# A change to a kernel

A Trainium2 kernel in raw Bass. Each change is traced through the code before it is run; then its result is given, and at the end why.

## The inputs

From the reference program:

~~~python
D_MODEL = 1024
BATCH = 1
SEQ = 512
DEPTH = 2
GRID_W = 64
CTX_LEN = 256
HEAD_DIM = 64
GROUP_W = D_MODEL // 4
N_HEADS = GROUP_W // HEAD_DIM
N_KV_HEADS = N_HEADS // 2
GQ = N_HEADS // N_KV_HEADS
KV_W = N_KV_HEADS * HEAD_DIM
IN_W = 5 * GROUP_W + 2 * (GROUP_W + 2 * KV_W)
SHORT_CONV = 3
CONF_CONV = 31
WINDOW = 128
Q_BLOCK = 128
N_EXPERTS = 16
EXPERT_FF = D_MODEL
CAPACITY_FACTOR = 2
ROPE_THETA = 10000.0
EPS = 1e-6
DEPTH_2 = 1
GDN_HEADS = 4
GDN_HEAD_DIM = 128
GDN_WIDTH = GDN_HEADS * GDN_HEAD_DIM
CONV_WIDTH = 4
CHUNK = 64
SWA_HEADS = 8
SWA_HEAD_DIM = 64
SWA_WIDTH = SWA_HEADS * SWA_HEAD_DIM
DILATED_CONFIGS = ((128, 1), (512, 4), (2048, 16))
BAND_BLOCK = 128
MIX_WIDTH = GDN_WIDTH + SWA_WIDTH
IN_SIZES = (3 * GDN_WIDTH, GDN_WIDTH, GDN_HEADS, GDN_HEADS, SWA_WIDTH, SWA_WIDTH, SWA_WIDTH)
IN_COLS = sum(IN_SIZES)
IN_SPLITS = tuple(int(c) for c in np.cumsum(IN_SIZES)[:-1])
D_FF = 2816
FFN_CONV_WIDTH = 3
RMS_EPS = 1e-6
L2_EPS = 1e-6
def setup_inputs(seed=0):
    out = dict(first_inputs(seed))
    for name, value in second_inputs(seed + 1).items():
        if name != "x":
            out[name + "_2"] = value
    return out
def setup_inputs(seed=0):
    import zlib
    import numpy as np
    out = dict(_drawn_inputs(seed))
    spreads = {}
    factors = {'ada_b': 2.932,
     'norm1_g': 6.313,
     'norm2_g': 6.537,
     'conv_b_b': 64.0,
     'conv_ln_g': 200.0,
     'conv_ln_b': 200.0,
     'sink': 8.0,
     'q_norm_g': 57.565,
     'k_norm_g': 179.969,
     'final_g': 4.461,
     'ln1_2': 3.564,
     'gdn_norm_2': 6.349,
     'ln2_2': 11.122,
     'ln_f_2': 21.485}
    for name, (base, spread) in spreads.items():
        noise = np.random.default_rng([zlib.crc32(name.encode()), seed]).standard_normal(out[name].shape)
        drawn = base * np.exp(spread * noise) if base else spread * noise
        out[name] = __import__('jax').numpy.asarray(drawn.astype(out[name].dtype))
    for name, factor in factors.items():
        out[name] = (out[name] * factor).astype(out[name].dtype)
    return out
~~~

## The kernel

This version passes the check below. Parts that the changes do not touch are left out, as marked.

~~~python
import numpy as np
import concourse.bass as bass
from concourse import mybir
from contextlib import ExitStack
F32 = mybir.dt.float32
F32R = mybir.dt.float32r
U32 = mybir.dt.uint32
ALU = mybir.AluOpType
ACT = mybir.ActivationFunctionType
AX = mybir.AxisListType
D = 1024
NRING = 3
# ... lines 13 to 21 left out
V_LN1, V_LN2, V_CQ, V_FC = V_L + 2 * V_LN, V_L + 2 * V_LN + 8, V_L + 2 * V_LN + 16, V_L + 2 * V_LN + 64
NVEC = V_FC + 66
R_GDN, R_SINK, R_QK = 0, 128, 136
# ... lines 25 to 30 stand in the diff
        self.sem, self.n, self.at, self.sure = sem, 0, {}, False
    def __call__(self, *names):
        self.n += 1
        for name in names:
            name = name if isinstance(name, tuple) else (name,)
            assert self.at.get(name, self.n) == self.n, name
            self.at[name] = self.n
        return 1
    def __getitem__(self, name):
        name = name if isinstance(name, tuple) else (name,)
        return self.at[name] if self.sure else self.at.get(name, 1)
# ... lines 42 to 49 left out
class Ring:
    def __init__(self, slots, freed):
        self.slots, self.freed, self.i = slots, freed, -1
    def take(self, *free):
        self.i += 1
        k, before = self.slots[self.i % len(self.slots)], {}
# ... lines 56 to 59 left out
        return k, [(done.sem, n) for done, n in before.items()]
# ... lines 61 to 69 left out
def weight_steps():
    loads, steps, laid = [], [], {}
    def add(name, lead, row, nk, col, w, mode):
        if mode == "f":
            halves = [(0, 8, c, min(256, w - c)) for c in range(0, w, 256)]
        else:
            halves = [(k, min(4, nk - k), 0, w) for k in range(0, nk, 4)]
        for k0, nj, c0, cw in halves:
            ld = dict(name=name, lead=lead, row=row + 128 * k0, col=col + c0, nj=nj, cw=cw, at=laid.get(name, 0),
                      steps=[], slots=(0, 1, 2))
            laid[name] = ld["at"] + 128 * nj * cw
            loads.append(ld)
            if mode == "raw":
                parts = [(None, k0, nj, 0)]
            elif mode == "f":
                parts = [((slice(0, 8), slice(c, min(c + 128, cw))), 0, 8, c0 + c) for c in range(0, cw, 128)]
            else:
                parts = [((slice(j, j + 2), slice(0, cw)), k0 + j, 2, 0) for j in range(0, nj, 2)]
            for part, kk, n, cc in parts:
                st = dict(i=len(steps), load=len(loads) - 1, raw=mode == "raw", part=part, k0=kk, n=n, c0=cc)
                ld["steps"].append(st)
                steps.append(st)
# ... lines 92 to 95 left out
    for l in range(2):
        first, start = len(loads), len(steps)
        for c0, cw in ((768, 512), (0, 512), (512, 256)):
# ... lines 99 to 118 left out
        if l == 1:
            for ld in loads[first + 1:wide]:
                ld["slots"] = (0, 1, 2, 3)
        for ld in loads[wide:]:
            ld["slots"] = (7, 8, 9, 4, 5, 6, 10, 0, 1, 2, 3) if l else (4, 5, 6, 8, 3, 12, 13, 9, 11, 1, 2, 0)
        for ld in loads[wide - (4 if l else 3):]:
            ld["expert"] = True
        if l == 0:
            last = len(loads)
            ada(1, LATE)
            for ld in loads[last:]:
# ... lines 130 to 136 stand in the diff
    add("w_in2", (), 0, 8, 1536, 512, "k")
    third, mix = len(loads), len(steps)
    for half in (0, 512):
        for k0 in (512, 0) if half == 0 else (0, 512):
            add("w_out2", (), k0, 4, half, 512, "k")
    for r0, r1 in FFN:
        for c0 in range(r0, r1, 512):
            for wt in ("w_gate2", "w_up2"):
                add(wt, (), 0, 8, c0, min(512, r1 - c0), "f")
        for half in (0, 512):
            add("w_down2", (), r0, (r1 - r0) // 128, half, 512, "k")
    for ld in loads[third:]:
        ld["slots"] = (0, 1, 2, 3)
    for st in steps[mix:mix + LOOK + 1]:
# ... lines 151 to 154 left out
    for ld in loads:
# ... lines 156 to 159 left out
        ld.update(slot=k, n=count[k], before=last.get(k), after=split if k in (4, 5, 6, 10) else None)
# ... lines 161 to 165 left out
        for st in ld["steps"]:
# ... lines 167 to 173 left out
    next(ld for ld in loads if ld["slot"] == NRING)["rows"] = True
    next(ld for ld in loads if ld["slot"] == NRING and ld["lead"][0])["sums"] = True
    next(ld for ld in loads[third:] if ld["slot"] == NRING)["scratch"] = True
# ... lines 177 to 198 left out
def attention_plan(l, need_ctx):
    T = 6
    items = [(m, t, h) for m in range(2) for t in range(T if need_ctx else 4) for h in (0, 2, 1, 3)]
    parts = [0, 1] if need_ctx else [0]
    units = [(0, u) for u in range(4, 12)] + [(1, u) for u in EARLY] if need_ctx else []
    plan, keys, now = [], [], [0]
# ... lines 205 to 316 left out
def experts_plan(need_ctx):
    T = 6 if need_ctx else 4
    plan, late, work = [], [], []
# ... lines 320 to 431 left out
def second_plan():
    plan = []
    later = [("col", n, c) for n in ("qb", "kb") for c in range(4)] + [("tok", n, k) for n in ("vb", "z") for k in (0, 2, 4, 6)]
    units = (4, 5, 6, 7, 0, 1, 2, 3)
    for k, piece in enumerate(later):
        if 0 < k <= 8:
            plan.append(("sum", k - 1, units[k - 1]))
        if k < 8:
            plan.append(("square", k, units[k], units[k - 2]))
        plan.append(piece)
# ... lines 442 to 448 stand in the diff
            plan += [("turn", k - 5, 4), ("values", k - 5)]
        if k == 9:
            plan.append(("eg",))
# ... lines 452 to 483 left out
            plan.append(chunks.pop(0))
    assert not chunks
# ... lines 486 to 492 stand in the diff
        def sem(name):
            return es.enter_context(nc.semaphore(name))
# ... lines 495 to 497 left out
        RT_W = sb("ROUTER", 128, 2, 8, 32)
        X = sb("X", 128, 6, D)
        RING = sb("RING", 128, NRING, 2048)
        with nc.sbuf_tensor("WHL", [128, 2, NQ, 1024], F32R) as WHL:
            WH, WL = WHL[:, 0, :, :], WHL[:, 1, :, :]
# ... lines 503 to 506 left out
        SM = sb("SM", 128, 512)
# ... lines 508 to 513 left out
        with nc.sbuf_tensor("AS", [128, 15360], F32R) as AS:
# ... lines 515 to 529 left out
        rows_in, mask_in, bias_in = sem("rows_in"), sem("mask_in"), [sem(f"bias_in{i}") for i in range(2)]
        weights_in = [sem(f"weights_in{i}") for i in range(NRING + 11)]
        P, A, V, G = Done(pe), Done(act), Done(dve), Done(pool)
        N_CONSTS = 16 * 3
        def ar(off, *dims):
            return shaped(AR, off, dims)
        def rf(off, *dims):
            return shaped(RF, off, dims)
        def asp(off, *dims):
            return shaped(AS, off, dims)
# ... lines 540 to 546 stand in the diff
            return weights_at[ld["name"]][ld["at"]:ld["at"] + 128 * n].rearrange("(p n) -> p n", n=n)
        def landing(ld):
            if ld["slot"] < NRING:
# ... lines 550 to 554 left out
            else:
                b = (rf(8192, 2048), rf(10240, 2048), ar(4096, 2048), rf(6144, 2048), ar(2048, 2048),
# ... lines 557 to 560 left out
        def halves(st):
            nj, cw = st["n"], st["part"][1].stop - st["part"][1].start
            h, lo = WH[:, st["q"], 0:nj * cw], WL[:, st["q"], 0:nj * cw]
            return h.rearrange("p (j n) -> p j n", j=nj), lo.rearrange("p (j n) -> p j n", j=nj)
        where = {}
        def held(*key):
            k = where.get(key, (0,))
            return PS[:, 512 * k[0]:512 * k[-1] + 512]
# ... lines 569 to 628 left out
        GX, GC = ar(0, 1024), ar(1024, 1024)[0:64, :]
# ... lines 630 to 632 left out
        CD, CE = [rf(8704, 512), rf(9216, 512)], [rf(9728, 512), ar(10688, 512)]
        HTH2, HTL2 = rr(0, 8, 512), rr(4096, 8, 512)
        XG, HN2, JUNK = ar(0, 4, 1024), ar(4096, 4, 1024), [ar(8192 + 1024 * t, 1024) for t in range(4)]
        KTOK, VTOK = ar(0, 4, 4, 128), ar(2048, 4, 4, 128)
        C = ar(4096, 12, 512)
# ... lines 638 to 646 stand in the diff
        BIAS = [ar(14336, 512), ar(14848, 512)]
        UU, TT_, AT, AQ = rf(0, 4, 512), rf(2048, 4, 512), rf(4096, 4, 512), rf(6144, 4, 512)
        WS = [XS[:, 512 * i:512 * i + 512] for i in range(4)]
        CMS = [CON[:, C_ROPE:C_ROPE + 512], TM0, TM1, ROW[:, R_QK:R_QK + 512]]
        AZ, RESET = TM0[0:4, :], TM1[0:4, :]
        SQ = [CMS[0], CMS[3]]
        BC, GCC, EG, KDC = (SM[:, 16 * i:16 * i + 16] for i in (8, 9, 10, 11))
        DL = SM[:, 192:208].rearrange("p (h t) -> p h t", t=4)
        RW, NWT = ar(8192, 4, 4, 128), ar(6144, 4, 512)
# ... lines 656 to 670 left out
        def sync(e):
# ... lines 672 to 675 left out
            for ld in loads:
                if "consts" in ld:
                    e.dma_start(CON[:, C_MP:NCONST], consts[:, C_MP:NCONST]).then_inc(consts_in, 16)
                    e.dma_start(ROW[:, :], rows.to_broadcast([128, NROW])).then_inc(consts_in, 16)
                    e.dma_start(SM[0:4, 500:502], heads).then_inc(consts_in, 16)
                if "router" in ld:
                    for l in range(2):
                        e.dma_start(RT_W[:, l, :, :], router[l].rearrange("(j p) e -> p j e", p=128)).then_inc(router_in, 16)
# ... lines 684 to 699 left out
                if ld["before"] is not None:
                    for st in ld["before"]["steps"]:
                        if st["raw"]:
                            e.wait_ge(pe, P["w", st["i"]])
                        elif st["pool"]:
                            e.wait_ge(pool, G["lo", st["i"]])
                        else:
                            e.wait_ge(dve, V["lo", st["i"]])
# ... lines 708 to 723 left out
        def tensor(e):
            todo, freed = iter(steps), {}
            every = Ring([(i,) for i in range(8)], freed)
            def bank(ring, key, *free):
                k, before = ring.take(*free)
                for s, n in before:
                    e.wait_ge(s, n)
                where[key] = k
                return held(*key)
            def weights():
# ... lines 734 to 738 left out
                if st["pool"]:
                    e.wait_ge(pool, G["lo", st["i"]])
                else:
                    e.wait_ge(dve, V["lo", st["i"]])
# ... lines 743 to 780 left out
            def project(l, need_ctx):
# ... lines 782 to 785 left out
                for f, s, t0, n in order:
                    if f not in got:
                        got[f] = weights()
                    st, h, lo = got[f]
# ... lines 790 to 808 left out
                for m in range(2):
                    for t in range(6):
                        where["pm", l, m, t] = None
                    for _ in range(4):
                        st, h, lo = weights()
# ... lines 814 to 840 left out
            def turn_keys(ring, l, m, t, need_ctx):
# ... lines 842 to 844 left out
                if m:
                    e.wait_ge(pool, G["rt", l, m, t])
# ... lines 847 to 857 left out
            def attend(l, need_ctx):
# ... lines 859 to 864 left out
                for what, *k in plans[l][0]:
# ... lines 866 to 920 left out
                    elif what == "values":
# ... lines 922 to 924 left out
                        at = [blocks_of(l, i - 1 + r, m, t) for r in range(2)]
# ... lines 926 to 946 left out
            def route(l, need_ctx):
                T = 6 if need_ctx else 4
# ... lines 949 to 1094 left out
            def columns(names, fresh=None, ring=every):
                for c, name in enumerate(names):
                    st, h, lo = weights()
# ... lines 1098 to 1154 left out
            def between():
                flow, rule = Ring([(i,) for i in range(4)], freed), Ring([(i,) for i in range(4, 8)], freed)
                mix_steps = {}
                for what, *k in plan2:
# ... lines 1159 to 1184 left out
                    elif what == "scalars":
                        o = bank(rule, ("scalars",), (V, ("scalars",)))
                        e.wait_ge(dve, V["g",])
                        turned(o, 4, [BR[:, z] for z in tiles4], ("br",))
                        turned(o[:, 16:32], 4, [GR[:, z] for z in tiles4], ("scalars",))
# ... lines 1190 to 1196 stand in the diff
                        for z in tiles4:
# ... lines 1198 to 1204 stand in the diff
                        for z in tiles4:
                            ins = e.matmul(o[:, z], C[:, 4 + h, z], C[:, h, z], start=True, stop=True)
                        ins.then_inc(pe, P(("kq", h)))
# ... lines 1208 to 1212 left out
                    elif what == "cm":
                        n, h = k
                        o = bank(rule, ("cm", n, h), (A, ("ws", n, h)))
                        e.wait_ge(pool, G["cm", n, h])
# ... lines 1217 to 1235 left out
                    elif what == "nw":
# ... lines 1237 to 1239 left out
                        e.wait_ge(pool, G["rw", 3])
# ... lines 1241 to 1257 left out
                    elif what == "out":
                        t, = k
                        z, vn = tiles4[t], VNS[t % 2]
                        if t < 3:
                            o = bank(rule, ("ds", t), (V, ("state", t)))
                            e.wait_ge(act, A["vnew", t])
                            e.wait_ge(pool, G["kdec", t])
# ... lines 1265 to 1291 left out
            for l in range(2):
# ... lines 1293 to 1300 left out
                if need_ctx:
                    for n, u in enumerate(LATE):
                        for q in range(2):
                            ada(every, 1, u, q)
                        if n:
                            ada(every, 1, LATE[n - 1], 3)
                    ada(every, 1, LATE[-1], 3)
# ... lines 1308 to 1320 stand in the diff
                for n in range(4 * (1 - half), 8 - 4 * half, 2):
                    turn = 4 * (1 - half)
                    tokens(every, ("mix2", half), V, 8, n, lambda j: YH2[(j + turn) % 8], lambda j: YL2[(j + turn) % 8])
            tokens(every, ("mix2", 1), V, 8, 4, lambda j: YH2[j], lambda j: YL2[j], 4, 2)
# ... lines 1325 to 1338 left out
        def scalar(e):
            todo = iter(ahead)
            def weights():
                for st in next(todo):
# ... lines 1343 to 1354 left out
                    e.activation(h, load_buffer(ld)[:, js, cs], ACT.Copy).then_inc(act, A(("hi", st["i"])))
            def ada(l, u, q):
                if q < 2:
                    weights()
                elif q == 2:
# ... lines 1360 to 1362 left out
                    e.activation(ROW4, held("ada", l, u), ACT.Copy).then_inc(act, A(("adarow", l, u)))
            def preload(fn, c):
                e.activation(SM[0:1, c:c + 1], CON[0:1, C_ONE:C_ONE + 1], fn)
            def square(dst, key, t, src, c):
                e.activation(dst, src[:, t, :], ACT.Square, accum_out=SM[:, c + t:c + t + 1]).then_inc(act, A(("ss", key, t)))
            def root(key, t, c):
                e.wait_ge(dve, V["ms", key, t])
                e.activation(SM[:, c + t:c + t + 1], SM[:, c + t:c + t + 1], ACT.Sqrt).then_inc(act, A(("rms", key, t)))
# ... lines 1371 to 1438 left out
            def roots(l, need_ctx):
# ... lines 1440 to 1443 left out
                e.activation(SM[:, 16:52], SM[:, 16:52], ACT.Sqrt).then_inc(act, A(("drms", l)))
# ... lines 1445 to 1458 left out
            def attend(l, need_ctx):
# ... lines 1460 to 1464 left out
                for what, *k in plans[l][0]:
# ... lines 1466 to 1481 left out
                    elif what == "halve":
                        z = slice(0, 768 if need_ctx else 512)
                        e.wait_ge(dve, V["gated", l, 1 if need_ctx else 0, 1])
                        for j in range(2):
                            e.activation(YHI[j][:, z], YT[:, j, z], ACT.Copy).then_inc(act, A(("yhi", l, j)))
# ... lines 1487 to 1505 left out
                    elif what == "flip":
# ... lines 1507 to 1512 left out
                        e.activation(ETB[i % 4][:, 0:n1], held("eT", l, i)[:, 0:n1], ACT.Copy).then_inc(act, A(("eT", l, i)))
# ... lines 1514 to 1526 left out
                    elif what == "values":
# ... lines 1528 to 1531 left out
                        e.activation(SHARE[i // 2 % 2], held("pv", l, i)[:, 128:256], ACT.Copy).then_inc(act, A(("pv", l, i)))
                A.at["attended", l] = A.n
            def mix_out(l):
                z = slice(0, 512 if l else 768)
                e.wait_ge(dve, V["attended", l])
                for j in range(2, 8):
                    src = YT[:, j, z] if j < 4 else YT2[:, j - 4, z]
                    e.activation(YHI[j][:, z], src, ACT.Copy).then_inc(act, A(("yhi", l, j)))
# ... lines 1540 to 1545 left out
            def route(l, need_ctx):
                T = 6 if need_ctx else 4
# ... lines 1548 to 1555 left out
                e.activation(PARTS[:, 0:512], held("parts", l, 0), ACT.Copy).then_inc(act, A(("parts", l, 0)))
# ... lines 1557 to 1560 left out
            def experts(l, need_ctx):
                T, n_ = (6, 96) if need_ctx else (4, 64)
                for what, *k in plans[l][1]:
# ... lines 1564 to 1583 left out
                    elif what == "low2":
# ... lines 1585 to 1587 left out
                        e.activation(CU[n % 2][0:32, :], CT[n % 2][32:64, :], ACT.Copy).then_inc(act, A(("low2", l, n)))
# ... lines 1589 to 1604 left out
                    elif what == "result":
# ... lines 1606 to 1616 left out
                        elif stage == 1:
                            e.wait_ge(dve, V["downB", l, ex, half])
                            e.activation(CE[i % 2][0:32, :], CD[i % 2][32:64, :], ACT.Copy).then_inc(act, A(("dn2", l, i)))
# ... lines 1620 to 1633 left out
                    elif what == "route":
# ... lines 1635 to 1639 left out
                        e.activation(st[:, 0:512], held("route", l, g, 0), ACT.Copy).then_inc(act, A(("route", l, g, 0)))
# ... lines 1641 to 1661 left out
            def attend2(i):
# ... lines 1663 to 1684 left out
                if 0 <= i - 4 < n_items:
                    h, qt = heads2[i - 4]
                    if h % 2 and qt == 3:
                        e.wait_ge(pe, P["ybT", h // 2])
                        e.activation(YBT[:, h // 2, :], held("ybT", h // 2), ACT.Copy).then_inc(act, A(("ybT", h // 2)))
            def between():
                for what, *k in plan2:
                    if what == "col":
# ... lines 1693 to 1695 left out
                        e.activation((QB if name == "qb" else KB)[:, c, :], held(name, c), ACT.Copy).then_inc(act, A((name, c)))
                    elif what == "tok":
                        name, n = k
                        weights()
                        for t in range(4 if n == 6 else 0):
                            e.wait_ge(pe, P[name, t])
                            if name == "vb":
                                e.activation(VB[:, t, :], held(name, t), ACT.Copy).then_inc(act, A((name, t)))
# ... lines 1704 to 1716 left out
                    elif what == "turn":
                        t, f0 = k
                        e.wait_ge(pe, P["tok", t, f0])
# ... lines 1720 to 1725 stand in the diff
                    elif what == "decay":
                        h, = k
                        e.wait_ge(dve, V["dec", h])
                        e.activation(WS[h], WS[h], ACT.Exp).then_inc(act, A(("dec", h)))
                        e.wait_ge(pe, P["gb", h])
                        e.activation(CMS[h], held("gb", h), ACT.Exp).then_inc(act, A(("egb", h)))
                    elif what == "kdc":
                        e.activation(KDC, KDC, ACT.Exp).then_inc(act, A(("kdc",)))
                    elif what == "first":
                        h, = k
                        e.wait_ge(pe, P["u0T", h])
                        e.activation(TT_[:, h, :], held("u0T", h), ACT.Copy).then_inc(act, A(("u0T", h)))
                    elif what == "cm":
# ... lines 1739 to 1742 left out
                        e.activation(WS[h], held("cm", n, h), ACT.Copy).then_inc(act, A(("ws", n, h)))
                    elif what == "nw":
                        h, = k
                        e.wait_ge(pe, P["nw", h])
                        e.activation(NWT[:, h, :], held("nw", h), ACT.Copy, scale=-1.0).then_inc(act, A(("nw", h)))
                    elif what == "vnew":
# ... lines 1749 to 1752 left out
                        e.activation(VNS[t % 2], held("vnew", t), ACT.Copy).then_inc(act, A(("vnew", t)))
# ... lines 1754 to 1769 left out
                    elif what == "y2":
# ... lines 1771 to 1776 left out
                        e.activation(YH2[j], YAT[:, j, :] if j < 4 else YBT[:, j - 4, :], ACT.Copy).then_inc(act, A(("y2", j)))
# ... lines 1778 to 1792 left out
            for l in range(2):
                need_ctx = l == 0
                T = 6 if need_ctx else 4
# ... lines 1796 to 1808 left out
                if l:
                    e.wait_ge(pe, P["logits", 1])
                    e.dma_start(FG, frow[0:1, :].to_broadcast([128, D])).then_inc(rows_in, 16)
# ... lines 1812 to 1817 left out
            for half, c in enumerate((28, 0)):
                z = slice(512 * half, 512 * half + 512)
                for t in range(4):
                    e.wait_ge(dve, V["sent", 1, 7, t, half])
                    e.activation(HN2[:, t, z], X[:, t, z], ACT.Square, accum_out=SM[:, c + t:c + t + 1]
# ... lines 1823 to 1825 left out
            for t in range(4):
                e.wait_ge(pool, G["xg", t])
                square(JUNK[t], "2b", t, XG, 16)
                if t:
                    root("2b", t - 1, 20)
                else:
# ... lines 1832 to 1844 stand in the diff
            e.activation(AZ, AZ, ACT.Exp, scale=-1.0).then_inc(act, A(("gexp",)))
            e.wait_ge(dve, V["gone"])
            e.activation(AZ, AZ, ACT.Ln).then_inc(act, A(("gln",)))
            e.activation(SM[0:4, 502:503], SM[0:4, 500:501], ACT.Exp).then_inc(act, A(("alog",)))
# ... lines 1849 to 1854 left out
            e.dma_start(VECY, frow[1:2, :].to_broadcast([128, D])).then_inc(rows_in, 16)
# ... lines 1856 to 1858 left out
            for part, r0, pairs in ffn_plan():
# ... lines 1860 to 1864 left out
                for n, (f, fl) in enumerate(pairs):
# ... lines 1866 to 1869 left out
                    e.activation(GH[:, fl, :], GS[(slot + n) % 6], ACT.Copy).then_inc(act, A(("gh", f)))
# ... lines 1871 to 1877 left out
        def vector(e):
            todo = iter(ahead)
            def weights():
                for st in next(todo):
                    if st["raw"] or st["pool"]:
                        continue
                    h, lo = halves(st)
                    js, cs = st["part"]
                    e.wait_ge(act, A["hi", st["i"]])
                    e.tensor_tensor(lo, load_buffer(loads[st["load"]])[:, js, cs], h.bitcast(F32), ALU.subtract
                                    ).then_inc(dve, V(("lo", st["i"])))
# ... lines 1889 to 1906 left out
            def mean_square(key, t, c=0):
                e.wait_ge(act, A["ss", key, t])
                e.tensor_scalar(SM[:, 6 + t:7 + t], SM[:, t:t + 1], 1.0 / D, EPS, ALU.mult, ALU.add).then_inc(dve, V(("ms", key, t)))
# ... lines 1910 to 1939 left out
            def project(l, need_ctx):
# ... lines 1941 to 1944 left out
                def convolve_some():
                    for s, tap in pieces[:each]:
# ... lines 1947 to 1955 left out
                        else:
                            j, i = tap
                            d, w = j - 15, vb + V_CB + 2 * j + i
                            lo, hi = max(0, -d), min(n, n - d)
# ... lines 1960 to 2018 left out
            def mean_heads(l, need_ctx):
# ... lines 2020 to 2022 left out
                e.tensor_scalar(SM[:, 16:52], SM[:, 16:52], 1.0 / 64, EPS, ALU.mult, ALU.add).then_inc(dve, V(("dms", l)))
# ... lines 2024 to 2079 left out
            def attend(l, need_ctx):
# ... lines 2081 to 2084 left out
                for what, *k in plans[l][0]:
# ... lines 2086 to 2091 left out
                    elif what == "inverse":
                        e.wait_ge(act, A["drms", l])
                        e.reciprocal(SM[:, 16:52], SM[:, 16:52]).then_inc(dve, V(("rinv", l)))
# ... lines 2095 to 2196 left out
            def route(l, need_ctx):
                T = 6 if need_ctx else 4
# ... lines 2199 to 2218 left out
                e.tensor_tensor(a3, l3, mxb, ALU.subtract).then_inc(dve, V(("centred", l)))
# ... lines 2220 to 2243 left out
                for s, t0, n in streams(l)[:2 if need_ctx else 1]:
                    e.wait_ge(pe, P["posT", l, s])
                    e.tensor_copy(ar(6240 + 16 * t0, 16 * n), held("posT", l, s)[:, 0:16 * n]).then_inc(dve, V(("pos", l, s)))
# ... lines 2247 to 2389 left out
            def split2(hi, lo, name, vcol):
                for j in range(8):
                    e.wait_ge(act, A[name, j])
                    e.scalar_tensor_tensor(lo[:, j, :], held(name, j), VEC[:, vcol + j:vcol + j + 1],
                                           hi[:, j, :].bitcast(F32), ALU.mult, ALU.subtract).then_inc(dve, V((name, j)))
# ... lines 2395 to 2422 left out
            def between():
                idb = IDN.unsqueeze(1).to_broadcast([128, 4, 128])
                m0 = CON[:, C_LEV:C_LEV + 128].unsqueeze(1).to_broadcast([128, 4, 128])
                for what, *k in plan2:
# ... lines 2427 to 2440 left out
                    elif what == "unit":
                        i, f = k
                        wk = WS[i % 2]
                        e.wait_ge(act, A["norm2", f])
                        e.reciprocal(wk, wk).then_inc(dve, V())
# ... lines 2446 to 2451 stand in the diff
                    elif what == "decay":
                        h, = k
                        gb = held("gb", h)
                        e.wait_ge(pe, P["gb", h])
                        e.wait_ge(dve, V.n)
                        for t, z in enumerate(tiles4):
                            gc = GCC[:, 4 * t + h:4 * t + h + 1]
                            e.tensor_scalar(WS[h][:, z], gb[:, z], gc, 0.0, ALU.subtract, ALU.min).then_inc(dve, V())
                            names = [("dec", h)] if t == 3 else []
                            e.tensor_tensor(KDC[:, 4 * t + h:4 * t + h + 1], gb[:, 128 * t + 127:128 * t + 128], gc, ALU.subtract
                                            ).then_inc(dve, V(*names))
                    elif what == "head":
# ... lines 2464 to 2466 left out
                        e.wait_ge(pool, G["causal", h])
                        e.tensor_tensor(AT[:, h, :], held("kk", h), WS[h], ALU.mult).then_inc(dve, V(("kkd", h)))
                        e.wait_ge(dve, V.n)
                        e.wait_ge(pe, P["bb", h])
                        e.tensor_tensor(AT[:, h, :], held("bb", h), AT[:, h, :], ALU.mult).then_inc(dve, V(("at", h)))
# ... lines 2472 to 2547 left out
            for l in range(2):
                need_ctx = l == 0
                T = 6 if need_ctx else 4
# ... lines 2551 to 2566 left out
            def norm_scale(t):
# ... lines 2568 to 2571 left out
                e.tensor_scalar(rr_, r2, SM[:, 6 + t:7 + t], None, ALU.mult).then_inc(dve, V())
# ... lines 2573 to 2580 left out
            for t in range(4):
# ... lines 2582 to 2584 left out
                else:
                    e.wait_ge(act, A["rms", "2a", 3])
                    e.reciprocal(SM[:, 6:10], SM[:, 6:10]).then_inc(dve, V())
                e.wait_ge(act, A["ss", "2b", t])
                e.wait_ge(dve, V.n)
                e.tensor_scalar(r2, SM[:, 16 + t:17 + t], r, r, ALU.mult, ALU.mult).then_inc(dve, V())
                e.wait_ge(dve, V.n)
                e.tensor_scalar(r2, r2, 1.0 / D, EPS, ALU.mult, ALU.add).then_inc(dve, V(("ms", "2b", t)))
# ... lines 2593 to 2595 left out
            split2(HTH2, HTL2, "xT", V_LN1)
            for t in range(4):
                e.wait_ge(dve, V["hn", "2b", t])
                e.tensor_scalar(X[:, t, :], XG[:, t, :], SM[:, 6 + t:7 + t], None, ALU.mult).then_inc(dve, V())
            for f in range(12):
                weights()
# ... lines 2602 to 2609 stand in the diff
            e.wait_ge(dve, V.n)
            e.scalar_tensor_tensor(GR, GR, 0.0, AZ, ALU.max, ALU.add).then_inc(dve, V())
            e.tensor_scalar(SM[0:4, 502:503], SM[0:4, 502:503], -1.0, None, ALU.mult).then_inc(dve, V())
            e.wait_ge(dve, V.n)
            e.tensor_scalar(GR, GR, SM[0:4, 502:503], None, ALU.mult).then_inc(dve, V())
            e.wait_ge(mask_in, 32)
            e.wait_ge(dve, V.n)
            e.tensor_tensor_scan(GR, RESET, GR, 0.0, ALU.mult, ALU.add).then_inc(dve, V(("g",)))
# ... lines 2618 to 2622 left out
            for part, r0, pairs in ffn_plan():
# ... lines 2624 to 2629 left out
                for n, (f, fl) in enumerate(pairs):
# ... lines 2631 to 2636 left out
                    e.tensor_tensor(GL[:, fl, :], g_, GH[:, fl, :].bitcast(F32), ALU.subtract).then_inc(dve, V(("gl", f)))
# ... lines 2638 to 2642 left out
        def gpsimd(e):
            todo = iter(ahead)
            def weights(n=1):
                for _ in range(n):
                    for st in next(todo):
                        if st["raw"] or not st["pool"]:
                            continue
                        h, lo = halves(st)
                        js, cs = st["part"]
                        e.wait_ge(act, A["hi", st["i"]])
                        e.tensor_tensor(lo, load_buffer(loads[st["load"]])[:, js, cs], h.bitcast(F32), ALU.subtract
                                        ).then_inc(pool, G(("lo", st["i"])))
            def turn(l, t, need_ctx):
# ... lines 2656 to 2662 left out
                e.tensor_tensor(sv, sv, SSD[:, t, h0:6].unsqueeze(2).to_broadcast([128, 6 - h0, 64]), ALU.mult
                                ).then_inc(pool, G())
                e.wait_ge(pool, G.n)
                e.tensor_tensor(src, src, ROW[:, R_QK + 384 * l + 64 * h0:R_QK + 384 * l + 384], ALU.mult
                                ).then_inc(pool, G())
                e.wait_ge(pool, G.n)
                if t < 4:
                    co = C_ROPE + 128 * t
                    cos = CON[:, co:co + 64].unsqueeze(1).to_broadcast([128, 6, 64])
                    e.tensor_tensor(T1.rearrange("p (h d) -> p h d", d=64), sv, cos, ALU.mult).then_inc(pool, G())
# ... lines 2673 to 2675 left out
                    for b_ in range(2):
                        for a_ in range(2):
                            sn = n5[:, a_, b_, :].unsqueeze(1).to_broadcast([128, 6, 16])
                            e.tensor_tensor(o5[:, :, a_, b_, :], s5[:, :, a_, 1 - b_, :], sn, ALU.mult).then_inc(pool, G())
                e.wait_ge(pool, G.n)
                if t < 4:
# ... lines 2682 to 2684 left out
                    e.tensor_tensor(qo, q1, q2, ALU.add).then_inc(pool, G())
                    e.tensor_tensor(rt[:, 256:384], T1[:, 256:384], T2[:, 256:384], ALU.add
                                    ).then_inc(pool, G(("rt", l, 1, t)))
                    return
                if h0 == 0:
                    q1 = src[:, 0:256].rearrange("p (k g d) -> p k g d", k=2, g=2)
                    qo = rt[:, 0:256].rearrange("p (g k d) -> p k g d", k=2, g=2)
                    e.tensor_copy(qo, q1).then_inc(pool, G())
                e.tensor_copy(rt[:, 256:384], QKV[:, t, 768:896]).then_inc(pool, G(("rt", l, 1, t)))
            weights(8)
            for l in range(2):
# ... lines 2696 to 2703 left out
                for half in range(2):
                    weights(4)
                    for t in range(0, nt, 1 + half):
                        z = slice(512 * half, 512 * half + 512)
                        e.wait_ge(dve, V["mix", l, half, t])
                        e.tensor_tensor(X[:, t, z], X[:, t, z], TMPB[(half * nt + t) % 4], ALU.add
                                        ).then_inc(pool, G(("x", l, half, t)))
# ... lines 2711 to 2737 left out
            for half in range(2):
                z = slice(512 * half, 512 * half + 512)
                for t in range(4):
# ... lines 2741 to 2746 stand in the diff
                return v.rearrange("p (t h) -> p t h", h=4)[:, t, :].unsqueeze(2).to_broadcast([128, 4, 128])
            for what, *k in plan2:
                if what in ("col", "tok", "early"):
                    weights()
                elif what == "values":
# ... lines 2752 to 2754 left out
                    e.tensor_tensor(VTOK[:, t, :, :], VTOK[:, t, :, :], by_token(BC, t), ALU.mult).then_inc(pool, G())
                elif what == "keys":
                    t, = k
                    e.wait_ge(act, A["tok", t, 4])
                    e.tensor_tensor(RW[:, t, :, :], KTOK[:, t, :, :], by_token(BC, t), ALU.mult).then_inc(pool, G())
                    e.wait_ge(pool, G.n)
                    e.wait_ge(act, A["eg",])
                    e.tensor_tensor(RW[:, t, :, :], RW[:, t, :, :], by_token(EG, t), ALU.mult).then_inc(pool, G(("rw", t)))
                elif what == "kdec":
                    t, = k
                    e.wait_ge(act, A["kdc",])
                    e.tensor_tensor(KTOK[:, t, :, :], KTOK[:, t, :, :], by_token(KDC, t), ALU.mult).then_inc(pool, G(("kdec", t)))
                elif what == "causal":
# ... lines 2768 to 2770 left out
                    e.tensor_tensor(d3, d3, cau, ALU.mult).then_inc(pool, G(("causal", h)))
                elif what == "mask":
# ... lines 2773 to 2778 left out
                    e.tensor_tensor(CMS[h].rearrange("p (t i) -> p t i", i=128),
                                    AT[:, h, :].rearrange("p (t i) -> p t i", i=128), mk, ALU.mult
                                    ).then_inc(pool, G(("cm", n, h)))
# ... lines 2782 to 2802 left out
def tables():
# ... lines 2804 to 2817 left out
    ang = np.concatenate([a_r, a_r, a_c, a_c], -1).astype(f)
    cos, sin = np.cos(ang).astype(f), np.sin(ang).astype(f)
    sgn = np.concatenate([-np.ones(16), np.ones(16)] * 2).astype(f)
# ... lines 2821 to 2823 left out
    for s in range(7):
        b = 1 << s
        m = (q // (2 * b) == k // (2 * b)) & ((k // b) % 2 == 1) & ((q // b) % 2 == 0)
# ... lines 2827 to 2835 stand in the diff
        dist = 128 * (3 - b) + q - k
        cnt = np.zeros((128, 128))
        for window, dil in ((128, 1), (512, 4), (2048, 16)):
            cnt += (dist >= 0) & (dist % dil == 0) & (dist <= window)
        for h in range(8):
            s = 2.0 ** -(h + 1.0)
# ... lines 2842 to 2849 stand in the diff
    return out
def kernel(**inputs):
    import concourse.bacc as _bacc
    from concourse.bass_utils import run_bass_kernel_spmd as _run
    g = {n: np.asarray(a) for n, a in inputs.items()}
    def col(a):
        return np.reshape(a, (-1, 128)).T
# ... lines 2857 to 2861 left out
    rows = [g["gdn_norm_2"][0], g["sink"][0], g["sink"][1]]
    for l in range(2):
        rows += [g["q_norm_g"][l]] * 4 + [g["k_norm_g"][l]] * 2
# ... lines 2865 to 2874 stand in the diff
        "vecs": np.concatenate(cols, 1), "rows": np.concatenate(rows)[None, :],
        "frow": np.stack([g["final_g"], g["ln_f_2"]]),
        "heads": np.stack([g["a_log_2"][0], g["dt_bias_2"][0]], 1),
        "consts": con, "hconst": hc, "bias": bias,
# ... lines 2879 to 2885 stand in the diff
    feeds, args = {}, []
    for n, a in arrays.items():
        a = np.ascontiguousarray(a)
        feeds[f"in_{n}_dram"] = a
        args.append(nc.dram_tensor(f"in_{n}_dram", a.shape, mybir.dt.from_np(a.dtype), kind="ExternalInput").ap())
    args.append(nc.dram_tensor("out_0_dram", (512, D), F32, kind="ExternalOutput").ap())
    program(nc, *args)
    r = _run(nc, [feeds], core_ids=[0])
    return r.results[0]["out_0_dram"].reshape(1, 512, D)
~~~

## The check

Each version is built for the chip and then run in the instruction-level simulator with its race detector on. The run must end, and the outputs must be finite and agree with the reference within bounds. A version can fail by a data race, a semaphore race, a deadlock, NaN or inf, wrong values, a read of memory that it has not written, or a refusal by the build. The simulator fills memory that was never written with NaN and refuses most reads of bytes that still belong to an earlier tile.

## Change 1, to the kernel above

~~~diff
--- before.py
+++ after.py
@@ -25,6 +25,7 @@
 NROW = R_QK + 768
 C_ID, C_ONE, C_MP, C_MN, C_IOTA, C_ROPE, C_LEV, C_CAU = 0, 128, 256, 384, 512, 576, 1088, 1984
 C_TOK = 2112
+BG_W = 36
 NCONST = C_TOK + 6
 class Done:
     def __init__(self, sem):
@@ -130,7 +131,7 @@
                 ld["slots"] = (1, 2, 8, 4, 5, 6)
     for c0 in (0, 512, 1024):
         add("w_in2", (), 0, 8, c0, 512, "f")
-    add("w_in2", (), 0, 8, 2048, 8, "f")
+    add("w_bg2", (), 0, 8, 0, BG_W, "f")
     for c0 in (2056, 2568):
         add("w_in2", (), 0, 8, c0, 512, "f")
     add("w_in2", (), 0, 8, 3080, 512, "k")
@@ -442,7 +443,7 @@
         if 0 < k <= 8:
             plan.append(("unit", k - 1, units[k - 1]))
         if k == 3:
-            plan.append(("scalars",))
+            plan += [("scalars",), ("rowhalves",)]
         if 1 <= k <= 4:
             plan.append(("turn", k - 1, 8))
         if 5 <= k <= 8:
@@ -486,7 +487,7 @@
     plan += [("y2", 4), ("y2", 5), ("y2", 6), ("y2", 7), ("out", 3), ("early",), ("flip", 2), ("mix", 0, 0), ("gate", 3), ("mix", 0, 1), ("mix", 0, 2), ("flip", 3), ("mix", 0, 3)]
     return plan + [("mix", 2, t) for t in range(4)] + [("y2", j) for j in range(4)]
 def program(nc, vecs, rows, frow, heads, consts, hconst, bias, x, ctxt, ada_w, w_in, w_out, router,
-            w_gate, w_up, w_down, w_in2, w_out2, w_gate2, w_up2, w_down2, out):
+            w_gate, w_up, w_down, w_in2, w_bg2, w_out2, w_gate2, w_up2, w_down2, out):
     with ExitStack() as es:
         def sb(name, *shape):
             return es.enter_context(nc.sbuf_tensor(name, list(shape), F32))
@@ -540,7 +541,7 @@
         def rr(off, *dims):
             return shaped(RR, off, dims)
         loads, steps, ahead = weight_steps()
-        weights_at = dict(ada_w=ada_w, w_in=w_in, w_out=w_out, w_gate=w_gate, w_up=w_up, w_down=w_down, w_in2=w_in2,
+        weights_at = dict(ada_w=ada_w, w_in=w_in, w_out=w_out, w_gate=w_gate, w_up=w_up, w_down=w_down, w_in2=w_in2, w_bg2=w_bg2,
                           w_out2=w_out2, w_gate2=w_gate2, w_up2=w_up2, w_down2=w_down2)
         def in_dram(ld):
             n = ld["nj"] * ld["cw"]
@@ -638,9 +639,10 @@
         Z = ar(10240, 4, 512)
         VB = ar(12288, 4, 512)
         QB, KB = rf(8192, 4, 512), rf(10240, 4, 512)
-        HSEL = RT_W[0:4, :, :, :].rearrange("p a b c -> p (a b c)")
+        HSEL = RT_W[0:36, :, :, :].rearrange("p a b c -> p (a b c)")
         FG = VECY
         BR, GR = VECY[0:4, 0:512], VECY[0:4, 512:1024]
+        GSP, BSP, HSP = (asp(o, 512)[0:36, :] for o in (10240, 10752, 11264))
         WF, XS = WIDE[:, :, :].rearrange("p a b -> p (a b)"), X[:, 4:6, :].rearrange("p a b -> p (a b)")
         EB2, ET2, SB2 = ([WF[:, 1024 * i + 512 * k:1024 * i + 512 * k + 512] for k in range(2)] for i in range(3))
         YH, YBT = shaped(WF, 3072, (4, 128)), shaped(WF, 3584, (4, 512))
@@ -1190,7 +1192,8 @@
                     elif what == "decay":
                         h, = k
                         o = bank(rule, ("gb", h), (A, ("egb", h)))
-                        e.matmul(o, HSEL[:, 128 * h:128 * h + 128], GR, start=True, stop=True).then_inc(pe, P(("gb", h)))
+                        e.wait_ge(dve, V["gsp",])
+                        e.matmul(o, HSP[:, 128 * h:128 * h + 128], GSP, start=True, stop=True).then_inc(pe, P(("gb", h)))
                     elif what == "head":
                         h, = k
                         o = bank(rule, ("kk", h), (V, ("kkd", h)))
@@ -1198,7 +1201,8 @@
                             ins = e.matmul(o[:, z], C[:, 4 + h, z], C[:, 4 + h, z], start=True, stop=True)
                         ins.then_inc(pe, P(("kk", h)))
                         o = bank(rule, ("bb", h), (V, ("at", h)))
-                        e.matmul(o, HSEL[:, 128 * h:128 * h + 128], BR, start=True, stop=True).then_inc(pe, P(("bb", h)))
+                        e.wait_ge(dve, V["bsp",])
+                        e.matmul(o, HSP[:, 128 * h:128 * h + 128], BSP, start=True, stop=True).then_inc(pe, P(("bb", h)))
                     elif what == "query":
                         h, = k
                         o = bank(rule, ("kq", h), (V, ("aq", h)))
@@ -1308,13 +1312,11 @@
             turn_tiles(HN2, "2b", lambda j: ("xT", j), lambda j: (V, ("xT", j)))
             columns([(V, ("qkvc", f)) for f in range(12)], "xT")
             st, h, lo = weights()
-            for i in range(2):
-                o = bank(every, ("bg", i), (A, ("beta",)) if i == 0 else (V, ("graw",)))
-                for j in range(8):
-                    for n, (w, x_) in enumerate(((h, HTH2), (h, HTL2), (lo, HTH2))):
-                        ins = e.matmul(o[0:4, :], w[:, j, 4 * i:4 * i + 4], x_[:, j, :], start=j == n == 0,
-                                       stop=j == 7 and n == 2)
-                ins.then_inc(pe, P(*([("w", st["i"]), ("bg", 1)] if i else [("bg", 0)])))
+            o = bank(every, ("bg",), (A, ("beta",)), (V, ("graw",)))
+            for j in range(8):
+                for n, (w, x_) in enumerate(((h, HTH2), (h, HTL2), (lo, HTH2))):
+                    ins = e.matmul(o[0:BG_W, :], w[:, j, :], x_[:, j, :], start=j == n == 0, stop=j == 7 and n == 2)
+            ins.then_inc(pe, P(("w", st["i"]), ("bg",)))
             between()
             e.wait_ge(dve, V["y2", 3])
             for half in range(2):
@@ -1720,6 +1722,13 @@
                         e.activation((KTOK if f0 == 4 else VTOK)[:, t, :, :],
                                      held("tok", t, f0).rearrange("p (a b) -> p a b", b=128), ACT.Copy
                                      ).then_inc(act, A(("tok", t, f0)))
+                    elif what == "rowhalves":
+                        e.wait_ge(mask_in, 32)
+                        e.wait_ge(pool, G["spare",])
+                        e.activation(HSP, HSEL, ACT.Copy).then_inc(act, A(("hsp",)))
+                        e.activation(BSP[0:4, :], BR, ACT.Copy).then_inc(act, A(("bhi",)))
+                        e.wait_ge(dve, V["g",])
+                        e.activation(GSP[0:4, :], GR, ACT.Copy).then_inc(act, A(("ghi",)))
                     elif what == "eg":
                         e.wait_ge(dve, V["scalars"])
                         e.activation(EG, GCC, ACT.Exp).then_inc(act, A(("eg",)))
@@ -1832,13 +1841,13 @@
                     root("2a", 3, 6)
             root("2b", 3, 20)
             e.dma_start(HSEL, hconst[:, 0:512]).then_inc(mask_in, 16)
-            e.dma_start(RESET, hconst[:, 512:1024]).then_inc(mask_in, 16)
+            e.dma_start(RESET, hconst[0:4, 512:1024]).then_inc(mask_in, 16)
             split2(HTH2, "xT", V_LN1)
             preload(ACT.Silu, 504)
             columns([("qkvc", f) for f in range(12)], silu_conv)
             weights()
-            e.wait_ge(pe, P["bg", 0])
-            e.activation(BR, held("bg", 0)[0:4, :], ACT.Sigmoid).then_inc(act, A(("beta",)))
+            e.wait_ge(pe, P["bg",])
+            e.activation(BR, held("bg")[0:4, :], ACT.Sigmoid).then_inc(act, A(("beta",)))
             e.wait_ge(dve, V["graw"])
             e.activation(AZ, GR, ACT.Abs).then_inc(act, A(("gabs",)))
             e.wait_ge(act, A.n)
@@ -2446,6 +2455,11 @@
                         e.wait_ge(dve, V.n)
                         e.scalar_tensor_tensor(C[:, f, :], wk, 128 ** -0.5 if f < 4 else 1.0, C[:, f, :], ALU.mult, ALU.mult
                                                ).then_inc(dve, V(("unit", f)))
+                    elif what == "rowhalves":
+                        e.wait_ge(act, A["bhi",])
+                        e.tensor_tensor(BSP[32:36, :], BR, BSP[0:4, :].bitcast(F32), ALU.subtract).then_inc(dve, V(("bsp",)))
+                        e.wait_ge(act, A["ghi",])
+                        e.tensor_tensor(GSP[32:36, :], GR, GSP[0:4, :].bitcast(F32), ALU.subtract).then_inc(dve, V(("gsp",)))
                     elif what == "scalars":
                         e.wait_ge(pe, P["scalars"])
                         e.tensor_copy(SM[:, 128:160], held("scalars")[:, 0:32]).then_inc(dve, V(("scalars",)))
@@ -2602,8 +2616,8 @@
                 e.wait_ge(pe, P["qkvc", f])
                 convolve(C[:, f, :], ("qkvc", f), 4, lambda j: VEC[:, V_CQ + 12 * j + f:V_CQ + 12 * j + f + 1])
             weights()
-            e.wait_ge(pe, P["bg", 1])
-            e.tensor_scalar(GR, held("bg", 1)[0:4, :], SM[0:4, 501:502], None, ALU.add).then_inc(dve, V(("graw",)))
+            e.wait_ge(pe, P["bg",])
+            e.tensor_scalar(GR, held("bg")[32:36, :], SM[0:4, 501:502], None, ALU.add).then_inc(dve, V(("graw",)))
             e.wait_ge(act, A["gexp",])
             e.tensor_scalar(AZ, AZ, 1.0, None, ALU.add).then_inc(dve, V(("gone",)))
             e.wait_ge(act, A["alog",])
@@ -2741,6 +2755,7 @@
                     e.wait_ge(dve, V["sent", 1, 7, t, half])
                     e.tensor_tensor(XG[:, t, z], X[:, t, z], FG[:, z], ALU.mult).then_inc(pool, G(*[("xg", t)] * half))
             e.wait_ge(dve, V["hn", "2b", 3])
+            e.memset(asp(10240, 1024)[0:36, :].bitcast(F32), 0.0).then_inc(pool, G(("spare",)))
             weights(2 + 12 + 1)
             cau = CON[:, C_CAU:C_CAU + 128].unsqueeze(1).to_broadcast([128, 4, 128])
             def by_token(v, t):
@@ -2827,9 +2842,9 @@
         con[:, C_LEV + 128 * s:C_LEV + 128 * s + 128] = m
     con[:, C_CAU:C_CAU + 128] = k >= q
     con[:, C_TOK:C_TOK + 6] = i[:, None] + 128 * np.arange(6)
-    hc = np.zeros((4, 1024), f)
+    hc = np.zeros((36, 1024), f)
     for h in range(4):
-        hc[h, 128 * h:128 * h + 128] = 1.0
+        hc[h, 128 * h:128 * h + 128] = hc[32 + h, 128 * h:128 * h + 128] = 1.0
     hc[:, 512:1024] = (np.arange(512) % 128 != 0)
     bias = np.zeros((8, 128, 512), f)
     for b in range(4):
@@ -2842,8 +2857,11 @@
             bias[h, :, 128 * b:128 * b + 128] = np.where(cnt > 0, 8.0 * (np.log(np.maximum(cnt, 1)) - s * dist), NEG)
     return con, hc, bias
 def as_loaded(weights):
-    out = {name: np.empty(a.size, np.float32) for name, a in weights.items()}
-    for ld in weight_steps()[0]:
+    loads, size = weight_steps()[0], {}
+    for ld in loads:
+        size[ld["name"]] = ld["at"] + 128 * ld["nj"] * ld["cw"]
+    out = {name: np.empty(size[name], np.float32) for name in weights}
+    for ld in loads:
         nj, cw, name = ld["nj"], ld["cw"], ld["name"]
         block = weights[name][ld["lead"]][ld["row"]:ld["row"] + 128 * nj, ld["col"]:ld["col"] + cw]
         out[name][ld["at"]:ld["at"] + 128 * nj * cw] = block.reshape(nj, 128, cw).transpose(1, 0, 2).reshape(-1)
@@ -2865,10 +2883,12 @@
     by_half = [np.arange(64) + 64 * h for h in (0, 2, 1, 3)]
     by_half = np.concatenate([np.arange(512)] + [512 + 256 * m + hr for m in range(2) for hr in by_half])
     con, hc, bias = tables()
+    bg = np.zeros((D, BG_W), np.float32)
+    bg[:, 0:4], bg[:, 32:36] = g["w_in_2"][0][:, 2048:2052], g["w_in_2"][0][:, 2052:2056]
     laid = as_loaded({
         "ada_w": g["ada_w"], "w_in": g["w_in"], "w_out": g["w_out"][:, by_half, :],
         "w_gate": g["w_gate"], "w_up": g["w_up"], "w_down": g["w_down"],
-        "w_in2": g["w_in_2"][0], "w_out2": g["w_out_2"][0], "w_gate2": g["w_gate_2"][0],
+        "w_in2": g["w_in_2"][0], "w_bg2": bg, "w_out2": g["w_out_2"][0], "w_gate2": g["w_gate_2"][0],
         "w_up2": g["w_up_2"][0], "w_down2": g["w_down_2"][0],
     })
     arrays = {
@@ -2879,7 +2899,7 @@
         "x": g["x"][0], "ctxt": g["ctx"][0], "ada_w": laid["ada_w"], "w_in": laid["w_in"], "w_out": laid["w_out"],
         "router": np.pad(g["router_w"], ((0, 0), (0, 0), (0, 16))),
         "w_gate": laid["w_gate"], "w_up": laid["w_up"], "w_down": laid["w_down"],
-        "w_in2": laid["w_in2"], "w_out2": laid["w_out2"], "w_gate2": laid["w_gate2"], "w_up2": laid["w_up2"],
+        "w_in2": laid["w_in2"], "w_bg2": laid["w_bg2"], "w_out2": laid["w_out2"], "w_gate2": laid["w_gate2"], "w_up2": laid["w_up2"],
         "w_down2": laid["w_down2"],
     }
     nc = _bacc.Bacc("TRN2", target_bir_lowering=False, num_devices=1)
~~~

### Trace

1. The hunks in order.
- `BG_W = 36`; the load of `w_in2` columns 2048:2056 becomes `w_bg2`, 36 wide, mode "f".
- `second_plan`: `("rowhalves",)` follows `("scalars",)` at k == 3.
- `program` and `weights_at` gain `w_bg2`.
- `HSEL` grows to `RT_W[0:36]`; `GSP, BSP, HSP` are `AS` elements 10240, 10752, 11264, each 512 wide, partitions 0:36.
- Tensor "decay" and "head": operands become `HSP` with `GSP` or `BSP`, new waits on `V["gsp"]`, `V["bsp"]`.
- Tensor: banks `("bg", 0)` and `("bg", 1)` merge into one bank `("bg",)`, output `o[0:36, :]`.
- Scalar "rowhalves" writes `HSP`, `BSP[0:4]`, `GSP[0:4]`; the `RESET` DMA is sliced; the Sigmoid reads `held("bg")[0:4]`.
- Vector "rowhalves" writes `BSP[32:36]`, `GSP[32:36]`; "graw" reads `held("bg")[32:36]`.
- GpSimd memsets `AS` 10240:11264, partitions 0:36.
- Host: `hc` has 36 rows, `as_loaded` sizes by loads, `bg` is built.

2. Does the host layout match the loads? For `w_bg2`, `halves = [(0, 8, 0, 36)]`: one load, nj = 8, cw = 36, at = 0, size 128·8·36 = 36864 = D·36. One step results, as the 8-wide load gave, so `weights(2 + 12 + 1)` keeps its count. `laid["w_in2"]` shrinks by 8192 elements; `size[name]` takes the end of the last load of that name, and `in_dram` uses the same `at`. `halves(st)` takes 288 of 1024 columns. Sizes agree.

3. The merged matmul. `w[:, j, :]` is [128, 36], `x_[:, j, :]` is [128, 512], the output [36, 512] fp32 is one bank. The trips run j = 0, n = 0 with `start`, through 24 matmuls, to j = 7, n = 2 with `stop`. One group owns the bank, in quadrants 0 and 1. Rows 0:4 take columns 2048:2052 (old i = 0, beta), rows 32:36 take 2052:2056 (old i = 1). The removed loop had no wait beyond those of `bank`; its two free names both move to the one `bank` call, and `P("w", ...)` stays on the last matmul. The ring `every` advances once instead of twice; lines 56 to 59, which form the waits, are left out.

4. Do two engines read the bank at once? Scalar: `e.wait_ge(pe, P["bg",])`, then reads `held("bg")[0:4, :]`. Vector: the same wait, then reads `held("bg")[32:36, :]`. Vector's preceding `weights()` waits only for `A["hi", ...]`, which Scalar increments before the Sigmoid; Scalar waits for `V["graw"]` only after it. Nothing orders the two reads. The Trainium skill, "PSUM — Partial Sum Buffer", counts read against read as a collision within one bank and quadrant, and reports different quadrants of one bank running clean. Partitions 0:4 are quadrant 0 and 32:36 quadrant 1, so the slice `[32:36, :]` keeps them apart. A detector that guarded whole banks would object; that remains a possibility only.

5. Is the "graw" instruction legal? Input in PSUM at partition 32, pointer scalar `SM[0:4, 501:502]` in SBUF at 0, output `GR` at 0. The Trainium skill, "VectorE: DVE Perf Modes", has the back end compare start partitions among SBUF inputs, for `tensor_tensor` and its kin; this `tensor_scalar` has one SBUF input, and the page's holding model treats differing start quadrants as runnable. In Vector "rowhalves" both inputs, `BR` and `BSP[0:4]`, start at partition 0; only the output starts at 32. No two SBUF inputs differ in quadrant.

6. Who writes `GSP`, `BSP`, `HSP` before the matmuls read 36 partitions? The memset covers 10240:11264, which is `GSP` (10240:10752) and `BSP` (10752:11264), so rows 4:32 are zero. `HSP` is written whole from `HSEL`, whose 36 rows come from `hconst[:, 0:512]`, now 36 rows. The end 11776 lies under 15360. The two DMAs still give `mask_in` 32; the full count means both landed.

7. Order of those writes. Scalar waits `G["spare"]` before all three copies. Vector's write of `BSP[32:36]` follows `A["bhi"]`, hence the memset. `GSP[0:4]` is copied after `V["g"]`, the scan that last writes `GR`. Tensor waits `V["gsp"]`; Vector incremented it after `A["ghi"]`, a count above `A["hsp"]` and `A["bhi"]`, so `HSP` is complete too. "head" waits `V["bsp"]` likewise.

8. Is `BR` complete when Scalar copies it? The Sigmoid and the copy share the engine, with no new self-wait. After the Sigmoid stand the Abs and `e.wait_ge(act, A.n)`, a count including "beta". That line precedes `between()`, given that "gexp" follows it and feeds `V["g"]`. Vector reads `BR` after `A["bhi"]`, later still. Vector's own read of `GR` comes through `A["ghi"]`, which waited on `V["g"]`. Each read has its wait.

9. Values. With hi the float32r copy and lo = `BR` − hi, column block h of `HSP` holds ones in rows h and 32 + h, so the product is hi[h] + lo[h]; rows 4:32 give 0·0. For h = 0 rows 0 and 32 add, for h = 3 rows 3 and 35. This rebuilds the row to nearly fp32, which the difference `gb − gc` in "decay" needs.

10. Is the memset legal? It writes an `F32R` tensor through `.bitcast(F32)`, and rows 4:32 then reach a float32r matmul from a float32 writer. The Trainium skill does not say whether the build checks the writer's dtype. The zero has the same bits either way, the address is 4-byte aligned, and the memory is SBUF, which GpSimd may write. No printed line shows a refusal, so the point stays open as a risk.

11. Does `AS` 10240:11776 still hold live data? The memset follows `e.wait_ge(dve, V["hn", "2b", 3])`, the last tile normalised under "2b", after all expert results were sent. Many of the printed second-model buffers use `ar`, `rf`, `rr`. How `AS` overlays `AR`, and which other names use it, is in lines 515 to 529, 569 to 628 and 656 to 670, left out. The same holds for later writers of `VECY`: the reads of `BR`, `GR` move earlier, and Tensor's "gb" and "bb" now wait behind the new reads, so any writer that waited on them stays ordered.

12. Can the new waits form a cycle? GpSimd's memset needs only `V["hn", "2b", 3]`, reached before `between()`. Scalar "rowhalves" needs `V["g"]`, incremented before Vector enters `between()`. Vector "rowhalves" needs Scalar at the same plan item; Scalar's earlier items wait only on earlier items. Tensor and GpSimd have no branch for "rowhalves" and skip it. "decay" and "head" come later in the plan than k == 3, since "decay" reads `GCC` from "scalars". Every wait points backward.

13. Weighing. No fault is certain from the printed lines. The possible ones rank: a build refusal of the float32-typed memset or the 36-row float32r operands, met first if real; the unordered reads of bank `("bg",)`; an unseen overlap in `AS`. The riskiest new access is the shared bank, closed by `held("bg")[32:36, :]` lying in another quadrant than `[0:4, :]`. The version is expected to pass.

Verdict before the run: it passes the check (chance of passing: 62 in 100).

### Result

The version passed the check. It also gave the right result on a Trainium2 chip.

## Why change 1 passed

A near version read memory that it had not written, or went out of bounds:

~~~text
RuntimeError: Attempt to read data for sbuf tensor AS (id: 21) accessed memory that's potentially conflicting with
  - AR (line 493, 
~~~

From that version to this one:

~~~diff
--- before.py
+++ after.py
@@ -2756,5 +2756,5 @@
                     e.tensor_tensor(XG[:, t, z], X[:, t, z], FG[:, z], ALU.mult).then_inc(pool, G(*[("xg", t)] * half))
             e.wait_ge(dve, V["hn", "2b", 3])
-            e.memset(ar(10240, 1024)[0:36, :], 0.0).then_inc(pool, G(("spare",)))
+            e.memset(asp(10240, 1024)[0:36, :].bitcast(F32), 0.0).then_inc(pool, G(("spare",)))
             weights(2 + 12 + 1)
             cau = CON[:, C_CAU:C_CAU + 128].unsqueeze(1).to_broadcast([128, 4, 128])
@@ -2858,6 +2858,9 @@
     return con, hc, bias
 def as_loaded(weights):
-    out = {name: np.empty(a.size, np.float32) for name, a in weights.items()}
-    for ld in weight_steps()[0]:
+    loads, size = weight_steps()[0], {}
+    for ld in loads:
+        size[ld["name"]] = ld["at"] + 128 * ld["nj"] * ld["cw"]
+    out = {name: np.empty(size[name], np.float32) for name in weights}
+    for ld in loads:
         nj, cw, name = ld["nj"], ld["cw"], ld["name"]
         block = weights[name][ld["lead"]][ld["row"]:ld["row"] + 128 * nj, ld["col"]:ld["col"] + cw]
~~~

The fragile place is rows 4:32 of `GSP` and `BSP`. The matmuls of "decay" and "head" read all 36 partitions, but the "rowhalves" branches write only rows 0:4 and 32:36. The memset `asp(10240, 1024)[0:36, :].bitcast(F32)` is the last writer of the other 28 rows before those reads. It covers elements 10240:11264, exactly `GSP` and `BSP`. Scalar waits on `G["spare"]` before its copies, and Tensor waits on `V["gsp"]` and `V["bsp"]`, which follow those copies.

The near version cleared `ar(10240, 1024)`, which addresses `AR`, while the operands are built by `asp` on `AS`. The message reports a read of `AS` conflicting with `AR`. It names the tensors, not the instruction; the likely reader is the first matmul on `GSP` or `BSP`, whose middle rows were not last written under the name `AS`. The deciding rule comes from the message and the check's description: for most reads, bytes must have been last written under the name that reads them. Whether equal offsets in `AR` and `AS` are the same bytes is not printed, so harm on a chip is unclear (not run). The second hunk, in `as_loaded`, only resizes host arrays, dropping 8192 unfilled elements of `w_in2` that no load reads; it touches no SBUF tensor.

The other risk, two unordered readers of bank `("bg",)`, is closed by `[0:4, :]` and `[32:36, :]` lying in different quadrants, which the Trainium skill, "PSUM — Partial Sum Buffer", reports as running clean. The chip run gave the right result.

The trace in hindsight. Step 6 decided it, matching the memset range 10240:11264 to `GSP` and `BSP` in `AS`; step 4 closed the shared bank. Step 13 put a build refusal first and called the shared bank the riskiest new access, whereas the near failure lay in the memset's tensor name; step 6 checked the offsets without saying why the name matters. The result settles step 10 (the build accepts the bitcast memset and the 36-row float32r operands), step 4 (the detector accepts the two quadrant reads) and step 11 (no harmful overlap showed). Steps 3, 11 and 12 rested partly on left-out lines: the ring waits, the overlay of `AS`, and the plan position of "decay" and "head". Step 8 inferred the position of `between()`.

To carry over. When a matmul operand is widened over padding partitions in SBUF that several tensors alias, check that every row it reads was last written through the same tensor name it is read by, and that the fill is ordered before the partial writes and the read.
